# A change to a kernel

A Trainium2 kernel in raw Bass. Each change is traced through the code before it is run; then its result is given, and at the end why.

## The inputs

From the reference program:

~~~python
D_MODEL = 1024
BATCH = 1
SEQ = 1024
DEPTH = 1
DEC_BATCH = 8
DEC_SEQ = 1
PAST_LEN = 4096
PAGE_SIZE = 128
N_GROUPS = 4
W_GRP = D_MODEL // N_GROUPS
HEAD_DIM = 64
H_A = W_GRP // HEAD_DIM
H_C = W_GRP // HEAD_DIM
H_M = 4
HEAD_DIM_M = W_GRP // H_M
G_B = 4
GB_DIM = W_GRP // G_B
CHUNK = 128
QBLK = 128
C_PAIRS = ((128, 1), (512, 4), (2048, 16))
C_WIN = 2048
N_MEM = 256
N_BUCKETS = 32
MAX_DIST = 2048
CONV_W = 3
D_FF = ((8 * D_MODEL // 3 + 127) // 128) * 128
FORGET_BIAS_MEAN = 2.0
EPS = 1e-6
NEG = -1e30
PROJ_WIDTHS = (W_GRP, W_GRP, W_GRP, H_A, W_GRP, W_GRP, W_GRP, W_GRP, W_GRP, W_GRP)
D_IN = sum(PROJ_WIDTHS)
kernel_name = 'hybrid_fox_sgu_dilated_mem_decoder_step'
_drawn_inputs = setup_inputs
def setup_inputs(seed: int = 0) -> dict:
    key = jax.random.key(seed)
    ks = iter(jax.random.split(key, 40))
    def nrm(shape, scale=1.0):
        return scale * jax.random.normal(next(ks), shape, jnp.float32)
    n_pages = PAST_LEN // PAGE_SIZE
    n_used = DEC_BATCH * n_pages
    n_pool = n_used + (n_used + 3) // 4
    cw = min(C_WIN, PAST_LEN)
    page_table = jax.random.permutation(next(ks), n_pool)[:n_used].reshape(DEC_BATCH, n_pages).astype(jnp.int32)
    return {
        'x_prompt': nrm((BATCH, SEQ, D_MODEL)),
        'x_sample': nrm((DEC_BATCH, DEC_SEQ, D_MODEL)),
        'mem_prompt': nrm((BATCH, N_MEM, D_MODEL)),
        'cache_a_k': nrm((DEPTH, n_pool, PAGE_SIZE, H_A, HEAD_DIM)),
        'cache_a_v': nrm((DEPTH, n_pool, PAGE_SIZE, H_A, HEAD_DIM)),
        'cache_a_logf': jax.nn.log_sigmoid(FORGET_BIAS_MEAN + nrm((DEPTH, n_pool, PAGE_SIZE, H_A))),
        'cache_c_k': nrm((DEPTH, DEC_BATCH, cw, H_C, HEAD_DIM)),
        'cache_c_v': nrm((DEPTH, DEC_BATCH, cw, H_C, HEAD_DIM)),
        'cache_mem_k': nrm((DEPTH, DEC_BATCH, N_MEM, H_M, HEAD_DIM_M)),
        'cache_mem_v': nrm((DEPTH, DEC_BATCH, N_MEM, H_M, HEAD_DIM_M)),
        'state_ffn_conv': nrm((DEPTH, DEC_BATCH, CONV_W - 1, 2 * D_FF)),
        'page_table': page_table,
        'norm_mix': 1.0 + nrm((DEPTH, D_MODEL), 0.02),
        'w_in': nrm((DEPTH, D_MODEL, D_IN), D_MODEL ** -0.5),
        'b_forget': FORGET_BIAS_MEAN + nrm((DEPTH, H_A), 0.5),
        'qk_gain': 1.0 + nrm((DEPTH, 6, HEAD_DIM), 0.02),
        'w_spatial': nrm((DEPTH, G_B, CHUNK, CHUNK), CHUNK ** -0.5),
        'b_spatial': 1.0 + nrm((DEPTH, G_B, CHUNK), 0.1),
        'rel_bias': nrm((N_BUCKETS, H_C), 0.1),
        'norm_mem': 1.0 + nrm((DEPTH, D_MODEL), 0.02),
        'w_mem_kv': nrm((DEPTH, D_MODEL, 2 * W_GRP), D_MODEL ** -0.5),
        'norm_out': 1.0 + nrm((DEPTH, D_MODEL), 0.02),
        'w_out': nrm((DEPTH, D_MODEL, D_MODEL), D_MODEL ** -0.5),
        'norm_ffn': 1.0 + nrm((DEPTH, D_MODEL), 0.02),
        'w_up': nrm((DEPTH, D_MODEL, 2 * D_FF), D_MODEL ** -0.5),
        'conv_w': nrm((DEPTH, CONV_W, 2 * D_FF), CONV_W ** -0.5),
        'conv_b': nrm((DEPTH, 2 * D_FF), 0.02),
        'w_down': nrm((DEPTH, D_FF, D_MODEL), D_FF ** -0.5),
    }
def setup_inputs(seed=0):
    import zlib
    import numpy as np
    out = dict(_drawn_inputs(seed))
    spreads = {}
    factors = {'norm_mix': 2.825,
     'norm_mem': 2.837,
     'norm_out': 3.573,
     'norm_ffn': 2.936,
     'conv_b': 5.106}
    for name, (base, spread) in spreads.items():
        noise = np.random.default_rng([zlib.crc32(name.encode()), seed]).standard_normal(out[name].shape)
        drawn = base * np.exp(spread * noise) if base else spread * noise
        out[name] = jnp.asarray(drawn.astype(out[name].dtype))
    for name, factor in factors.items():
        out[name] = (out[name] * factor).astype(out[name].dtype)
    return out
~~~

## The kernel

This version passes the check below. Parts that the changes do not touch are left out, as marked.

~~~python
import math
import numpy as np
import concourse.bass as bass
from concourse import mybir
from concourse.alu_op_type import AluOpType as ALU
from contextlib import ExitStack
P = 128
DM, SEQ, NSAMP, NMEM = 1024, 1024, 8, 256
COLS = NSAMP + SEQ
KC = DM // P
NT = SEQ // P
WG, HD, NH = 256, 64, 4
# ... lines 13 to 61 left out
for _n, _w in (("id", P), ("one", P), ("u", P), ("lm", 3), ("dm", 32), ("e8", 32), ("rs", 32)):
# ... lines 63 to 72 left out
def build(nc, t):
# ... lines 74 to 78 left out
    with ctx:
# ... lines 80 to 143 left out
        vst, o2 = at("vst", [P, 2, NT, 2 * HD + 2], f32, o2)
        nm, o2 = at("nm", [P, 2, 3], f32, o2)
        rc, o2 = at("rc", [P, 2, 2], f32, o2)
# ... lines 147 to 156 left out
        pts, o2 = at("pts", [P, 2, NT, P], f32, o2)
# ... lines 158 to 236 left out
        ps = ctx.enter_context(nc.psum_tensor("ps", [P, 8, 512], f32))
# ... lines 238 to 245 left out
        ident, ones, ustr = cv("id"), cv("one"), cv("u")
# ... lines 247 to 261 left out
        def S(name):
            if name not in sems:
                sems[name] = ctx.enter_context(nc.semaphore(name))
            return sems[name]
# ... lines 266 to 272 left out
        bank = {k: (6 if k[1] == "S" else prompt_no[k] % 4) for k in units}
# ... lines 274 to 283 left out
        def rows(k):
            return NSAMP if k[1] == "S" else P
        def xwhere(i):
            c0, w = ((516, NMEM), (0, 516), (516, 516))[i // 8]
            return slice(c0, c0 + w), w, i % 8, 1 if i < 8 else 0
        def xslot(i):
            return x7[:, i % 7, 0:xwhere(i)[1]]
        def xsem(i):
            return S(f"x_ld{i % 7}")
        def xtotal(i):
            return 16 * (i // 7 + 1)
        POS = {5: 0, 0: 1, 1: 2, 2: 3, 3: 4, 4: 5}
        WAT = [WID[b] for b in (5, 0, 1, 2, 3, 4)]
        def prev_in_bank(k):
            same = [m for m in units[:UI[k]] if bank[m] == bank[k]]
            return same[-1] if same else None
        def dve_last(k):
            return max([DI[m] + 1 for m in dve_units if UI[m] <= UI[k]], default=0)
        def zdst(k):
            if k[1] == "S":
                a, w = BLK[k[0]]
                return zs[:, a:a + min(w, 512)]
            return zo[:, prompt_no[k] % 4, :]
        def chunk_turns():
            turns = {u: [] for u in range(-1, NU)}
            for b in range(1, 5):
                for kc in range(KC):
                    turns[UI[(b - 1, kc if kc < 4 else 7)]].append(POS[b] * KC + kc)
            return turns
        CT = chunk_turns()
        CT_load = {u: [q + 4 for q in CT[u] if q + 4 < 6 * KC] for u in range(NU)}
        n_out = {0: 2, 1: 1, 2: 1, 3: 2, 4: 2, 5: 2}
        NKP = 48
        k_room = {u: 0.0 for u in range(NU)}
        for u_, (b_, t_) in enumerate(units):
            if UI[(0, 6)] <= u_ < UI[(4, 6)]:
                k_room[u_] = max(0.0, (5.6, 2.8, 5.6, 5.6, 5.6)[b_] - (2.2, 0.4, 1.0, 2.2, 1.4)[b_] - 0.67 * len(CT[u_])
                                 - (1.2 if t_ == 6 else 0.0))
        K_AT = {u: [] for u in range(NU)}
        acc_, n_ = 0.0, 0
        for u_ in range(NU):
            acc_ += k_room[u_]
            while n_ < NKP and acc_ * NKP >= (n_ + 1) * sum(k_room.values()) * 0.999:
                K_AT[u_].append(n_)
                n_ += 1
        assert n_ == NKP
        BIAS_PART = {units[units.index((0, 5)) + 1 + q]: q for q in range(4)}
        K_ASK = {u: [n + 4 for n in K_AT.get(u - 1, ()) if n + 4 < NKP] for u in range(NU)}
        NKA = NSAMP * PAGES // 4
        kpool = t["cache_a_k"].rearrange("o n p h e -> (o n) p (h e)")
        vrows = t["cache_a_v"].rearrange("o n (p r) h e -> (o n p) (r h e)", r=4)
        lfpool = t["cache_a_logf"].rearrange("o n p h -> (o n) (p h)")
        o_ka = t["o_ka"]; o_va = t["o_va"]; o_kc = t["o_kc"]; o_vc = t["o_vc"]; o_mk = t["o_mk"]; o_mv = t["o_mv"]
        def load_pages(sp, pool, seq, group, slot, pages=range(4), dst=ring, sem="ring_ld"):
            for j in pages:
                page = sp.value_load(ptab[0:1, bass.ds(seq * PAGES + (group * 4 + j), 1)], min_val=0, max_val=NPOOL - 1)
                sp.dma_start(dst[32 * j:32 * j + 32, slot, :, :].rearrange("p r c -> p (r c)"),
                             pool[bass.ds(page, 1)].rearrange("o (p r) c -> p (o r c)", r=4))\
                    .then_inc(S(f"{sem}{slot}"), 16)
        def ck_rows(cache, c, b0):
            if c == 0:
                v = cache[0, b0:b0 + 4, 1920:2048]
            elif c == 1:
                v = cache[0, b0:b0 + 4, 1536:1917:4]
            else:
                v = cache[0, b0:b0 + 4, 0:1521:16]
            return v.rearrange("b r h e -> r b (h e)")
        CROWS = [128, 96, 96]
        cm = [(DIL, c, b0) for b0 in (0, 4) for c in range(3)] + [(MEMG, c, b0) for b0 in (0, 4) for c in range(2)]
        NCM = len(cm)
        def cm_load(sp, dst, i, sem, key):
            g, c, b0 = cm[i]
            if g == DIL:
                src = ck_rows(t["cache_c_" + key], c, b0)
                n = CROWS[c]
            else:
                src = t["cache_mem_" + key][0, b0:b0 + 4, c * P:(c + 1) * P].rearrange("b r h e -> r b (h e)")
                n = P
            sp.dma_start(dst[0:n], src).then_inc(sem, 16)
        HEADS = [(ATT, hh) for hh in range(NH)] + [(MEMG, 0), (MEMG, 2)] + [(DIL, hh) for hh in range(NH)]
        PAIR = [0, 0, 1, 1, 2, 3, 4, 4, 5, 5]
        PAIR_GROUP = [ATT, ATT, MEMG, MEMG, DIL, DIL]
        STEPS = len(HEADS) * NT
        VCOL = [slice(0, HD + 1), slice(HD + 1, 2 * HD + 2)]
        DORD = [4, 5, 6, 7, 0, 1, 2, 3]
        S3_, S1_, S2_, S4_, A11_, A12_, A22_ = range(7)
        PROD = [("P1", 0)]
        for p in range(FT):
            PROD += [("P5", p), ("P6", p), ("P2", p), ("P7", p)] + ([("P1", p + 1)] if p + 1 < FT else []) \
                + [("P4", p), ("P3", p)]
        p_no = {x: n + 1 for n, x in enumerate(PROD)}
        NPROD = len(PROD)
        slotX, slotY, slotW, slotF = [0], [1], [2], [3]
        for p in range(FT):
            slotX.append(slotF[p]); slotY.append(slotW[p]); slotW.append(slotX[p]); slotF.append(slotY[p])
        GRAN = [((0, 1), f, f + 4) for f in (0, 4, 8, 12)] + [((d,), 16, FT) for d in (0, 1)] \
            + [((d,), a, b) for d in range(2, KC) for a, b in ((0, 8), (8, 15), (15, FT))]
        NG = len(GRAN)
        g_end = {d: max(n for n in range(NG) if d in GRAN[n][0]) for d in range(KC)}
        XT = [7, 6, 5, 4, 3, 2, 1, 0, "S"]
        SX = {0: 0, 2: 1, 3: 2, 1: 3}
        qdil = oN[:, :, WG:2 * WG]
        OCOL = {ATT: 0, DIL: WG, MEMG: 3 * WG}
        ALTERNATE = [7, 0, 6, 1, 5, 2, 4, 3]
        PREP_TWO = {0: "k0", 2: "k1", 4: "q1", 6: "q0"}
        PREP_MEM = {0: "k0", 3: "q0", 6: "q1"}
        def two(H):
            return HEADS[H][0] != MEMG
        def prep_piece(H, s):
            if H + 1 >= len(HEADS):
                return None
            return (PREP_TWO if two(H + 1) else PREP_MEM).get(s)
        def gcol(H, r0):
            return ssx[r0:r0 + HD, 11 + HEADS[H][0]:12 + HEADS[H][0]]
        def nblk(g):
            return qtile(g) + 1 if two(g // NT) else 4
        def qtile(g):
            H, s = divmod(g, NT)
            return s if not two(H) else ALTERNATE[s] if H + 1 < len(HEADS) else NT - 1 - s
        big_to = [0]
        for g_ in range(STEPS):
            big_to.append(big_to[-1] + (nblk(g_) > 4))
        FIRST = {"k0": 4, "k1": 5, "q1": 6, "q0": 7}
        prep_list = [(H, p) for H in range(len(HEADS)) for p in ((PREP_TWO if two(H) else PREP_MEM).values() if H else FIRST)]
        PN = {k: i + 1 for i, k in enumerate(prep_list)}
        NVA = NSAMP * PAGES // 4
        NV = NVA + NCM
        def vset(k):
            if k < NVA:
                return k // 8, k % 8 == 0, k % 8 == 7
            i = k - NVA
            ends = (3, 6, 8, 10)
            n = next(x for x in range(4) if i < ends[x])
            return 8 + n, i in (0, 3, 6, 8), i + 1 == ends[n]
        VA, VM = 28, 40
        M0, C0 = 4 * NT, 6 * NT
        v_step = [4 + k for k in range(VA)] + [M0 + (k - VA) * 16 // (VM - VA) for k in range(VA, VM)] + \
            [C0 + (k - VM) * 25 // (NV - VM) for k in range(VM, NV)]
        for k_ in range(32, NVA):
            v_step[k_] = max(v_step[k_], M0 + 6)
        V_AT = {}
        for k_, g_ in enumerate(v_step):
            V_AT.setdefault(g_, []).append(k_)
        def v_total(k):
            return 16 * (k // 4 + 1)
        def k_total(n):
            return 64 * (n // 4 + 1) if n < NKA else 64 * (NKA // 4) + 16 * ((n - NKA) // 4 + 1)
        SET_END = {}
        for k_ in range(NV):
            if vset(k_)[2]:
                SET_END[v_step[k_]] = SET_END.get(v_step[k_], []) + [(vset(k_)[0], k_)]
        K_STEP = {1 + 2 * i: NKP + i for i in range(NKA - NKP)}
        GMAX = [(0, 0, 16, 7, 256), (0, 16, 32, 1, 0), (1, 0, 32, 1, 0), (2, 0, 32, 1, 0)]
        TURN_MAX = {1: 0, 33: 1, 46: 2, 57: 3}
        SEND_MAX = {2: 0, 34: 1, 47: 2, 59: 3}
        CMK_AT = {35 + 2 * i + (2 if i >= 6 else 0): i for i in range(NCM)}
        block = ctx.enter_context(nc.Block())
        @block.sync
        def _(sp):
            sp.dma_start(prm_a[:, :], t["prm"][:, 0:PR["gain"][1]]).then_inc(S("prm_ld"), 16)
            def w_load(q):
                b, kc = divmod(q, KC)
                b -= 1
                src = t["w_in"][0, kc * P:(kc + 1) * P, BLK[b][0]:BLK[b][0] + WID[b]] if b >= 0 else \
                    t["w_mem"][0, kc * P:(kc + 1) * P, :]
                if q >= 4:
# ... lines 450 to 485 left out
            def pair(x, hp):
                return x[:, hp * P:(hp + 1) * P].rearrange("(t p) c -> p t c", p=P)
            def qk_load(hp):
                grp, par = PAIR_GROUP[hp], hp % 2
                nk = 2 if grp == MEMG else NT
                qd, kd = (qst0, kst0) if hp == 0 else (qst[:, par], kst[:, par])
                sp.dma_start(qd[:, :, :], pair(scr_q[grp], hp % 2)).then_inc(S(f"qk_ld{par}"), 16)
                sp.dma_start(kd[:, 0:nk, :], pair((o_ka, o_kc, o_mk)[grp], hp % 2)).then_inc(S(f"qk_ld{par}"), 16)
# ... lines 494 to 545 left out
            def v_load(hp):
                grp, par = PAIR_GROUP[hp], hp % 2
                nk = 2 if grp == MEMG else NT
                c = (hp % 2) * P
                src = (o_va, o_vc, o_mv)[grp][:, c:c + 2 * HD].rearrange("(t p) e -> p t e", p=P)
                sp.dma_start(vst[:, par, 0:nk, 1:1 + 2 * HD], src).then_inc(S(f"v_ld{par}"), 16)
# ... lines 552 to 631 left out
            def piece(p, half, q4):
# ... lines 633 to 636 left out
            def sums_load(p):
                if p:
                    sp.wait_ge(S("s_raw"), 16 * p)
                sp.dma_start(raw(p, S3_), piece(p, 1, 1)).then_inc(S("s_raw"), 16)
            def plain_load(p):
                if p:
                    sp.wait_ge(S("w_raw"), 48 * p)
                sp.dma_start(raw(p, A11_), piece(p, 0, 1)).then_inc(S("w_raw"), 16)
                sp.dma_start(raw(p, A12_), piece(p, 0, 0)).then_inc(S("w_raw"), 16)
                sp.dma_start(raw(p, A22_), piece(p, 1, 0)).then_inc(S("w_raw"), 16)
# ... lines 647 to 728 left out
            def wait(self, name, c):
                if c > self.cur.get(name, 0):
                    self.cur[name] = c
                    self.eng.wait_ge(S(name), c)
# ... lines 733 to 758 left out
        def _(pe):
# ... lines 760 to 812 left out
            def prep(H, piece):
                hp, i = PAIR[H], int(piece[1])
                src = (qst if piece[0] == "q" else kst)[:, hp % 2]
                bank_ = 3
                if hp == 0:
                    src = qst0 if piece[0] == "q" else kst0
                if H == 0:
                    bank_ = FIRST[piece]
                T_.wait(f"qk_ld{hp % 2}", 32 * (hp // 2 + 1))
                if H > 0 and (H, piece) != (1, "k0"):
                    T_.wait("p_lo", PN[(H, piece)] - 1)
                nb = 2 if piece == "k0" and not two(H) else 4
# ... lines 825 to 827 left out
            for u, k in enumerate(units):
                b, tt = k
                pk = prev_in_bank(k)
                if k == units[NU - 1]:
# ... lines 832 to 835 left out
                    for piece in FIRST:
                        prep(0, piece)
# ... lines 838 to 862 left out
                if tt == NT - 1 or (b == 5 and tt == 1):
                    pe.wait_ge(S("w_used"), (POS[b] + 1) * KC)
                    pe.sem_inc(S("z_done"), 1)
                if k == (5, 0):
                    stats(0)
                if k == (0, "S"):
                    stats(1)
                    page_transposes()
                if k == (0, 2):
                    stats(2)
                if k == (0, 4):
                    page_sums()
                if k == (2, 1):
                    pe.wait_ge(S("forget"), 3)
                    pe.wait_ge(S("lft_cp"), 4)
                    pe.matmul(ps[:, 7, 0:32], ustr, lf[:, 0:32], start=True, stop=False)
                    pe.matmul(ps[:, 7, 0:32], ones, npre[:, :], start=False, stop=True).then_inc(S("csum_pe"), 1)
                if k == (2, 3):
                    pe.wait_ge(S("forget"), 4)
                    pe.transpose(ps[0:32, 7, 64:64 + P], fb[:, 0:32], ident).then_inc(S("csum_pe"), 1)
                if b == 2 and tt not in ("S", 0, 1):
                    sgu(tt - 2)
                if k == (3, "S"):
                    sgu(6)
                if k == (3, 0):
                    sgu(7)
            def slot_free(g):
                if g >= 2:
                    T_.wait("s_nm" if two((g - 2) // NT) else "s_exp", g - 1)
            def qk(g):
                H, s = divmod(g, NT)
                W = P * nblk(g)
                if s == 1 and two(H):
                    T_.wait("p_lo", PN[(H, "q0")])
                if s == 4 and not two(H):
                    T_.wait("p_lo", PN[(H, "q1")])
                if s == 0:
                    T_.wait("p_lo", PN[(H, "q1" if two(H) else "q0")])
                    if HEADS[H][0] == ATT:
                        T_.wait(f"c_ld{H % 2}", 16 * (H // 2 + 1))
                        T_.wait("q_ones", H % 2 + 1)
                    else:
                        T_.wait("q_ones", H % 2 + 3)
                slot_free(g)
                if g in (48, 60):
                    T_.wait("gmax", 3 if g == 48 else 4)
                if g == 58:
                    T_.wait("mx", 4)
                p, bank_ = H % 2, 2 * (g % 2)
                if two(H):
                    q0 = qtile(g) * P
                    for c in range(0, W, 512):
                        w = min(512, W - c)
                        out = ps[:, bank_ + c // 512, 0:w]
                        pe.matmul(out, qhl[:, p, q0:q0 + P], khh[:, p, c:c + w], start=True, stop=False)
                        i = pe.matmul(out, q1c[0:HD + 2, p, q0:q0 + P], klc[:, p, c:c + w], start=False, stop=True)
                else:
                    q_ = qhl if s < 4 else q1c
                    for a in range(2):
                        q0, c = a * 512 + (s % 4) * P, a * NMEM
                        out = ps[:, bank_, c:c + NMEM]
                        pe.matmul(out, q_[:, p, q0:q0 + P], khh[:, p, c:c + NMEM], start=True, stop=False)
                        i = pe.matmul(out, q_[0:HD + 2, p, q0:q0 + P], klc[:, p, c:c + NMEM], start=False, stop=True)
                i.then_inc(S("s_qk"), 1)
            def tp(g):
                nb = nblk(g)
                T_.wait("s_exp", g + 1)
                T_.wait("s_eva", g)
                for j in range(min(nb, 4)):
                    i = pe.transpose(ps[:, 4, j * P:(j + 1) * P], lg[:, g % 2, j * P:(j + 1) * P], ident)
                i.then_inc(S("s_tpa"), 1)
                if nb > 4:
                    T_.wait("s_evb", big_to[g])
                    for j in range(4, nb):
                        i = pe.transpose(ps[:, 5, (j - 4) * P:(j - 3) * P], lg[:, g % 2, j * P:(j + 1) * P], ident)
                    i.then_inc(S("s_tpb"), 1)
            def pv_(g):
                H, s = divmod(g, NT)
                hp, nb = PAIR[H], nblk(g)
                T_.wait(f"v_ld{hp % 2}", 16 * (hp // 2 + 1))
                T_.wait("dve_set", 7)
                T_.wait("s_eva", g + 1)
                T_.wait("s_evb", big_to[g + 1])
                T_.wait("s_o", g)
                for j in range(nb):
                    if two(H):
                        i = pe.matmul(ps[:, 6, 0:HD + 1], pts[:, g % 2, j, :], vst[:, hp % 2, j, VCOL[H % 2]],
                                      start=(j == 0), stop=(j == nb - 1))
                    else:
                        a, m = divmod(j, 2)
                        i = pe.matmul(ps[:, 6, a * (HD + 1):(a + 1) * (HD + 1)], pts[:, g % 2, j, :], vst[:, hp % 2, m, VCOL[a]],
                                      start=(m == 0), stop=(m == 1))
                i.then_inc(S("s_pv"), 1)
            def v_sum(k):
                n, first, final = vset(k)
                T_.wait("dve_set", 7)
                T_.wait(f"vr_ld{k % 4}", v_total(k))
                T_.wait("e_act", 1 if k < 32 else 2 if k < NVA else 3 if n < 10 else 4)
                if first:
                    T_.wait("acc_cp", n)
                for q in range(4):
                    if k < NVA:
                        e_, v = sA[:, k // 8, 4 * (k % 8) + q, :], vring[:, k % 4, q, :]
                    else:
                        grp, c, b0 = cm[k - NVA]
                        nk = CROWS[c] if grp == DIL else P
                        e_, v = (sC if grp == DIL else sM)[0:nk, c, b0 + q, :], vring[0:nk, k % 4, q, :]
                    m = pe.matmul(ps[32 * q:32 * q + NH, 7, 0:WG], e_, v, start=first, stop=final)
                m.then_inc(S("v_used"), 1)
            pe.wait_ge(S("dve_z"), len(dve_units))
            pe.wait_ge(S("act_z"), NU)
            pe.wait_ge(S("q_ones"), 1)
            def turn(x):
                tt = XT[x]
                T_.wait("o_scaled", x + 1)
                if x < 2:
                    T_.wait("s_nm", STEPS - 1 + x)
                if x == 2:
                    T_.wait("den_cp", 1)
                    T_.wait("s_o", STEPS)
                if x == 4:
                    T_.wait("s_eva", STEPS)
                if x > 2:
                    T_.wait("o_lo", (1, 2, 3, 5, 6, 8)[x - 3])
                r = NSAMP if tt == "S" else P
                for j in range(KC):
                    src = oS[:, j // 2, (j % 2) * P:(j % 2 + 1) * P] if tt == "S" else oN[:, tt, j * P:(j + 1) * P]
                    m = pe.transpose(OBANK(x, r)[:, j // 4, j % 4, :], src, ident[0:r, 0:r])
                m.then_inc(S("ot_pe"), 1)
            for g in range(STEPS + 3):
                if 0 <= g - 2 < STEPS:
                    tp(g - 2)
                H, s = divmod(g, NT)
                piece = prep_piece(H, s)
                if piece:
                    prep(H + 1, piece)
                if g < STEPS:
                    qk(g)
                mine = V_AT.get(g, ())
                late = [k for k in mine if any(vset(n)[1] for n in mine if n <= k)]
                for k in mine:
                    if k not in late:
                        v_sum(k)
                if g == STEPS - 6:
                    T_.wait("acc_cp", NSET)
                    T_.wait("esum", 3)
                    for x in range(3):
                        for h in range(NH):
                            m = pe.matmul(ps[0:NSAMP, 7, 8 * x + h:8 * x + h + 1], small[:, x, 32 + h:64:NH], ones[:, 0:1],
                                          start=True, stop=True)
                    m.then_inc(S("samp_pe"), 1)
                if 0 <= g - 3 < STEPS:
                    pv_(g - 3)
                for k in late:
                    v_sum(k)
                if g in TURN_MAX:
                    i = TURN_MAX[g]
                    grp, a, b, bank_, c0 = GMAX[i]
                    T_.wait("pm", i + 1)
                    T_.wait("s_nm", g)
                    pe.transpose(ps[0:b - a, bank_, c0:c0 + P], small[:, grp, a:b], ident).then_inc(S("mx_pe"), 1)
                if g in SEND_MAX:
                    i = SEND_MAX[g]
                    grp, a, b, bank_, c0 = GMAX[i]
                    T_.wait("mx", i + 1)
                    T_.wait("s_nm", g)
                    pe.matmul(ps[:, bank_, c0 + P:c0 + P + b - a], mxb[0:b - a, :], ident[0:b - a, 0:b - a], start=True, stop=True)\
                        .then_inc(S("mx_pe"), 1)
                if STEPS - 1 <= g < STEPS + 1:
                    turn(g - STEPS + 1)
            def product(par, lhs_hi, lhs_lo, rhs_hi, rhs_lo, nk, before=None):
                for n in range(nk):
                    kc = n
                    if before:
# ... lines 1037 to 1173 left out
        def _(act):
# ... lines 1175 to 1284 left out
            def hi(H, piece):
                T_.wait("p_tp", PN[(H, piece)])
                i, p = int(piece[1]), H % 2
                if not two(H):
                    for a in range(2):
                        r0 = a * HD
                        if piece[0] == "q":
# ... lines 1292 to 1300 left out
                if piece[0] == "q":
                    z = ps[r0:r0 + HD, 3 if H else FIRST[piece], 0:512]
                    act.activation(qhl[0:HD, p, c], z, ACT.Copy, scale=gcol(H, r0))
                    m = act.activation(q1c[0:HD, p, c], z, ACT.Copy, scale=gcol(H, r0))
                else:
                    z = ps[r0:r0 + HD, 3 if H else FIRST[piece], 0:512]
# ... lines 1307 to 1321 left out
            def eva(g):
# ... lines 1323 to 1325 left out
                act.activation(pts[:, g % 2, 0:nb, :].rearrange("p b c -> p (b c)"), ps[:, 4, 0:nb * P],
# ... lines 1327 to 1359 left out
            for piece in FIRST:
                hi(0, piece)
            act.activation(fb[:, 0:1], fb[:, 0:1], ACT.Exp)
            for g in range(STEPS + 4):
# ... lines 1364 to 1368 left out
                piece = prep_piece(H, s)
                if piece:
                    hi(H + 1, piece)
                if g >= STEPS - 4:
                    T_.wait("s_o", g - 3)
# ... lines 1374 to 1390 left out
                if 36 <= g < 52:
                    T_.wait("ob_ld", 16)
                    T_.wait("dve_set", 7)
                    T_.wait("s_o", 4 * NT)
                    o_square((0, 2)[(g - 36) // 8], (g - 36) % 8)
                if 52 <= g < 60:
                    T_.wait("s_o", 6 * NT)
# ... lines 1398 to 1576 left out
        def _(dve):
            chain = [0]
            def link(ins):
                chain[0] += 1
                ins.then_inc(S("dve_chain"), 1)
                dve.wait_ge(S("dve_chain"), chain[0])
# ... lines 1583 to 1648 left out
            def k_mul(n):
                kv = ring[:, n % 4]
                dve.tensor_tensor(kv, kv, qb[:, n // 8:n // 8 + 1, :].broadcast_to([P, 4, WG]), ALU.mult).then_inc(S("dve_chain"), 1)
# ... lines 1652 to 1784 left out
            for u, k in enumerate(units):
# ... lines 1786 to 1789 left out
                def granule(n):
# ... lines 1791 to 1793 left out
                    dve.wait_ge(S("dve_chain"), multiplied[n])
# ... lines 1795 to 1834 left out
                    for t7 in (6,):
                        gate(t7)
                if b == 2 and tt not in ("S", 0, 1, 2):
                    gate(tt - 3)
                if k == (3, "S"):
                    gate(5)
                if k == (3, 1):
                    gate(7)
                if k == (4, 5):
                    early_softmax()
            def lo(H, piece):
                T_.wait("p_hi", PN[(H, piece)])
                i, p = int(piece[1]), H % 2
                if not two(H):
                    for a in range(2):
                        r0 = a * HD
                        if piece[0] == "q":
                            q_, c = q1c if i else qhl, slice(a * 512, (a + 1) * 512)
                            m = dve.scalar_tensor_tensor(out=q_[HD:P, p, c], in0=ps[r0:r0 + HD, 3, 0:512], scalar=gcol(H, r0),
                                                         in1=q_[0:HD, p, c].bitcast(f32), op0=ALU.mult, op1=ALU.subtract)
                        else:
                            c = slice(a * NMEM, (a + 1) * NMEM)
                            m = dve.tensor_tensor(klc[0:HD, p, c], ps[r0:r0 + HD, 3, 0:NMEM], khh[0:HD, p, c].bitcast(f32),
                                                  ALU.subtract)
                    m.then_inc(S("p_lo"), 1)
                    return
                c, r0 = slice(i * 512, i * 512 + 512), p * HD
                if piece[0] == "q":
                    m = dve.scalar_tensor_tensor(out=qhl[HD:P, p, c], in0=ps[r0:r0 + HD, 3 if H else FIRST[piece], 0:512],
                                                 scalar=gcol(H, r0), in1=qhl[0:HD, p, c].bitcast(f32),
                                                 op0=ALU.mult, op1=ALU.subtract)
                else:
                    m = dve.tensor_tensor(klc[0:HD, p, c], ps[r0:r0 + HD, 3 if H else FIRST[piece], 0:512], khh[0:HD, p, c].bitcast(f32),
                                          ALU.subtract)
                m.then_inc(S("p_lo"), 1)
            dve.wait_ge(S("z_done"), NU)
            lo(0, "k0")
            lo(0, "k1")
            finish_norm(pending)
            lo(0, "q1")
            lo(0, "q0")
            dve.memset(vst.rearrange("p a t e -> p (a t) e")[:, :, 0:2 * HD + 2:2 * HD + 1], 1.0).then_inc(S("dve_set"), 1)
            dve.memset(sso[:, :], 1.0)
            dve.memset(sC[:, :, :, :], NEG)
            dve.wait_ge(S("p_lo"), 4)
            dve.memset(ps[:, 7, 0:WG], 0.0).then_inc(S("dve_set"), 1)
            dve.wait_ge(S("ob_out0"), 64)
            dve.wait_ge(S("ob_out1"), 64)
            dve.wait_ge(S("crow_dram"), 64)
            def score(g):
                H, s = divmod(g, NT)
                grp, hh = HEADS[H]
                W = P * nblk(g)
                T_.wait("s_qk", g + 1)
                if two(H):
                    if grp == ATT:
                        T_.wait("toeA_ld", 16)
                        bias_ = toeA[:, 0:W][:, ::-1]
                    else:
                        T_.wait(f"toeC_ld{hh % 2}", 16 * (hh // 2 + 1))
                        bias_ = toeC[:, hh % 2, 0:W][:, ::-1]
                    if g >= 2:
                        T_.wait("s_tpa", g - 1)
                        T_.wait("s_tpb", big_to[g - 1])
                    dve.tensor_tensor_reduce(out=lg[:, g % 2, 0:W], in0=SBANK(g % 2)[:, 0:W], in1=bias_, scale=-1.0,
                                             scalar=3.0e38, op0=ALU.add, op1=ALU.min, accum_out=nm[:, g % 2, 0:1])\
                        .then_inc(S("s_nm"), 1)
                else:
                    T_.wait("s_exp", g - 1)
                    dve.tensor_reduce(out=nm[:, g % 2, 1:3], in_=SBANK(g % 2)[:, 0:W].rearrange("p (a c) -> p a c", a=2), axis=AX.X,
                                      op=ALU.max, negate=True).then_inc(S("s_nm"), 1)
            def evb(g):
                nb = nblk(g)
                if nb > 4:
                    T_.wait("s_tpb", big_to[g + 1])
                    T_.wait("s_pv", g - 1)
                    dve.tensor_copy(pts[:, g % 2, 4:nb, :].rearrange("p b c -> p (b c)"),
                                    ps[:, 5, 0:(nb - 4) * P]).then_inc(S("s_evb"), 1)
            def out(g):
                grp, hh = HEADS[g // NT]
                T_.wait("s_pv", g + 1)
                col = OCOL[grp] + hh * HD
                if two(g // NT):
                    one, o0 = ((0, 1), (HD, 0))[(g // NT) % 2]
                    dve.reciprocal(rc[:, g % 2, 0:1], ps[:, 6, one:one + 1]).then_inc(S("dve_chain"), 1)
                    chain[0] += 1
                    T_.wait("dve_chain", chain[0])
                    dve.tensor_scalar(oN[:, qtile(g), col:col + HD], ps[:, 6, o0:o0 + HD], rc[:, g % 2, 0:1],
                                      None, ALU.mult).then_inc(S("s_o"), 1)
                else:
                    z = ps[:, 6, 1:1 + 2 * HD].rearrange("p (a e) -> p a e", a=2)
                    dve.reciprocal(rc[:, g % 2, :], ps[:, 6, 0:2 * HD + 2:2 * HD + 1]).then_inc(S("dve_chain"), 1)
                    chain[0] += 1
                    T_.wait("dve_chain", chain[0])
                    dve.tensor_tensor(oN[:, qtile(g), col:col + 2 * HD].rearrange("p (a e) -> p a e", a=2), z,
                                      rc[:, g % 2, :].unsqueeze(2).broadcast_to([P, 2, HD]), ALU.mult).then_inc(S("s_o"), 1)
            def cm_dot(i):
                grp, c, b0 = cm[i]
                nk = CROWS[c] if grp == DIL else P
                kv = ring[0:nk, i % 4]
                T_.wait("qb_ld", 32 if grp == DIL else 48)
                T_.wait(f"ring_ld{i % 4}", k_total(NKA + i))
                link(dve.tensor_tensor(kv, kv, (qdil if grp == DIL else qb)[0:nk, b0:b0 + 4, :], ALU.mult))
                dst = (sC if grp == DIL else sM)[0:nk, c, b0:b0 + 4, :]
                dve.tensor_reduce(out=dst, in_=kv.rearrange("p b (h e) -> p (b h) e", e=HD), axis=AX.X, op=ALU.add)\
                    .then_inc(S("k_used"), 1)
            def dil_bias():
                T_.wait("k_used", NKA + 6)
                for c in range(3):
                    nk = CROWS[c]
                    m = dve.tensor_tensor(sC[0:nk, c], sC[0:nk, c], bsamp[0:nk, c:c + 1, :].broadcast_to([nk, 8, NH]),
                                          ALU.add)
                link(m)
            def w_out(d):
                dve.wait_ge(S(f"wgt_ld{d % 2}"), 16 * (d // 2 + 1))
                g = gain[:, 2, :].unsqueeze(2).broadcast_to([P, KC, P])
                dve.tensor_tensor(wost(d)[:, :, :], wost(d)[:, :, :], g, ALU.mult).then_inc(S("wo_gain"), 1)
            def w_out_lo(d):
                dve.wait_ge(S("wo_hi"), d + 1)
                dve.tensor_tensor(wolo[:, d % 2], wost(d)[:, :, :], woh(d).bitcast(f32), ALU.subtract)\
                    .then_inc(S("wo_split"), 1)
            def scale_early(tt):
                T_.wait("rs_o", 2)
                dve.tensor_scalar(oN[:, tt, 0:WG], oN[:, tt, 0:WG], rso[:, tt:tt + 1], None, ALU.mult)
                v = oN[:, tt, 2 * WG:4 * WG].rearrange("p (g c) -> p g c", g=2)
                dve.tensor_tensor(v, v, rso[:, 8 + tt:24 + tt:8].unsqueeze(2).broadcast_to([P, 2, WG]), ALU.mult)
            def scale_last(x):
                tt = XT[x]
                T_.wait("rs_o", 3 if x < 2 else 4 if x < 5 else 5)
                dve.tensor_scalar(oN[:, tt, WG:2 * WG], oN[:, tt, WG:2 * WG], rso[:, 24 + tt:25 + tt], None, ALU.mult)\
                    .then_inc(S("o_scaled"), 1)
            u_, v_ = zs[:, BLK[2][0]:BLK[2][0] + WG], zs[:, BLK[2][0] + WG:BLK[2][0] + 2 * WG]
            def by_head(ap):
                return ap.rearrange("p (h e) -> p h e", e=HD)
            def bc(ap):
                return ap.unsqueeze(2).broadcast_to([8, NH, HD])
            def sample_gate():
                link(dve.tensor_tensor(by_head(prod8[:, 1, :]), by_head(v_), bc(pv("w00", 8)), ALU.mult))
                link(dve.tensor_tensor(by_head(prod8[:, 1, :]), by_head(prod8[:, 1, :]), bc(pv("b0", 8)), ALU.add))
                dve.tensor_tensor(oS[:, 2, :], prod8[:, 1, :], u_, ALU.mult).then_inc(S("oS"), 1)
                dve.wait_ge(S("oS"), 1)
            def sample_out(g):
                dve.wait_ge(S("acc_ld"), 16 * 12)
                if g == 0:
                    link(dve.tensor_tensor(acc8[:, 0:2], acc8[:, 0:2], acc8[:, 2:4], ALU.add))
                    link(dve.tensor_tensor(acc8[:, 0], acc8[:, 0], acc8[:, 1], ALU.add))
                    dve.wait_ge(S("en_act"), 2)
                    dve.wait_ge(S("den_cp"), 1)
                acc = (acc8[:, 0] if g == 0 else accx[:, g - 1]).rearrange("p h e -> p (h e)")
                pos, vv = ((0, zs[:, 512:768]), (1, zs[:, BLK[4][0]:BLK[4][0] + WG]), (3, None))[g]
                den, en = small[0:8, g, 148:152], small[0:8, g, 136:140]
                dd, rd = small[0:8, g, 140:144], small[0:8, g, 144:148]
                if g < 2:
                    link(dve.tensor_tensor(dd, den, en, ALU.add))
                    link(dve.reciprocal(rd, dd))
                    link(dve.tensor_tensor(by_head(prod8[:, 0, :]), by_head(vv), bc(en), ALU.mult))
                    link(dve.tensor_tensor(prod8[:, 0, :], prod8[:, 0, :], acc, ALU.add))
                    dve.tensor_tensor(by_head(oS[:, pos, :]), by_head(prod8[:, 0, :]), bc(rd), ALU.mult)\
                        .then_inc(S("oS"), 1)
                    dve.wait_ge(S("oS"), g + 2)
                else:
                    link(dve.reciprocal(rd, den))
                    dve.tensor_tensor(by_head(oS[:, pos, :]), by_head(acc), bc(rd), ALU.mult).then_inc(S("oS"), 1)
            def turn_lo(x):
                r = NSAMP if XT[x] == "S" else P
                dve.wait_ge(S("o_hi"), x + 1)
                dve.tensor_tensor(ocols(hlo, x), OBANK(x, r), ocols(hhi, x).bitcast(f32), ALU.subtract).then_inc(S("o_lo"), 1)
            for g in range(STEPS + 3):
                H, s = divmod(g, NT)
                if 0 <= g - 2 < STEPS:
                    evb(g - 2)
                if g < STEPS:
                    score(g)
                piece = prep_piece(*divmod(g - 1, NT)) if g else None
                if piece:
                    lo((g - 1) // NT + 1, piece)
                if g in K_STEP:
                    n = K_STEP[g]
                    T_.wait(f"ring_ld{n % 4}", k_total(n))
                    k_mul(n)
                if g - 1 in K_STEP:
                    n = K_STEP[g - 1]
                    T_.wait("dve_chain", multiplied[n])
                    k_sum(n)
                if g >= 3:
                    out(g - 3)
                if g in TURN_MAX:
                    column_max(TURN_MAX[g])
                if g in SEND_MAX:
                    max_copy(SEND_MAX[g])
                if g == 2:
                    subtract_a(0)
                if g == 32:
                    forget_bias(1)
                    maxima(0, 4, 8)
                if g == 35:
                    subtract_a(1)
                    new_weight(0)
                if g in CMK_AT:
                    cm_dot(CMK_AT[g])
                if g == 45:
                    dil_bias()
                    new_key(1)
                    maxima(1, 0, 8)
                if g == 56:
                    T_.wait("k_used", NKA + NCM)
                    maxima(2, 0, 8)
                if g == 48:
                    subtract_cm(1)
                    new_weight(1)
                if g == 60:
                    subtract_cm(2)
                if g == 54:
                    key_sums(0)
                if g == 55:
                    key_sums(1)
                if g == 63:
                    key_sums(2)
                if g in (56, 57):
                    w_out(g - 56)
                if g == 59:
                    sample_gate()
                if 68 <= g < 76:
                    scale_early(g - 68)
                if g == STEPS - 3:
                    T_.wait("samp_pe", 1)
                    dve.tensor_copy(small[0:8, :, 148:152], ps[0:8, 7, 0:24].rearrange("p (g h) -> p g h", h=8)[:, :, 0:NH])\
                        .then_inc(S("den_cp"), 1)
                if g == 75:
                    T_.wait("s_pv", 8 * NT)
                    w_out_lo(0)
                if g == STEPS - 2:
                    for x in range(2):
                        scale_last(x)
                if STEPS < g:
                    turn_lo(g - STEPS - 1)
            for x in range(2, 5):
                scale_last(x)
            dve.wait_ge(S("s_nm"), STEPS)
            dve.wait_ge(S("s_pv"), STEPS)
            w_out_lo(1)
            for x in range(5, 8):
                scale_last(x)
            sample_out(0)
            turn_lo(2)
            turn_lo(3)
            sample_out(1)
            sample_out(2)
            for x in range(4, 8):
                turn_lo(x)
            dve.wait_ge(S("rs_o"), 6)
            dve.wait_ge(S("oS"), 4)
            dve.tensor_tensor(oS[:, :, :], oS[:, :, :], rso[0:8, 32:36].unsqueeze(2).broadcast_to([8, 4, WG]), ALU.mult)\
                .then_inc(S("o_scaled"), 1)
            turn_lo(8)
            def c2(ap):
                return ap.rearrange("p (b c) -> p b c", b=2)
            def slot2(s):
                return ps[:, 2 * s:2 * s + 2, 0:HC]
            def add_x(d):
                if d == KC - 1:
                    dve.wait_ge(S("o_used"), KC)
                else:
                    dve.wait_ge(S("out_pe"), d + 1)
                dve.wait_ge(S("pre_ld"), 48) if d < 3 else dve.wait_ge(S("mid_ld"), 96)
                e = x2[:, XP[DORD[d]], :]
                if d < 2:
                    for ch, cs in enumerate(OPART):
# ... lines 2103 to 2259 left out
            for c in range(FT):
# ... lines 2261 to 2279 left out
                else:
                    dve.wait_ge(S("ms_cp"), 1)
                    dve.reciprocal(rstd_bc[:, 0:KC + 1], rstd_bc[:, 0:KC + 1]).then_inc(S("stat"), 1)
# ... lines 2283 to 2489 left out
~~~

## The check

Each version is built for the chip and then run in the instruction-level simulator with its race detector on. The run must end, and the outputs must be finite and agree with the reference within bounds. A version can fail by a data race, a semaphore race, a deadlock, NaN or inf, wrong values, a read of memory that it has not written, or a refusal by the build. The simulator fills memory that was never written with NaN and refuses most reads of bytes that still belong to an earlier tile.

## Change 1, to the kernel above

~~~diff
--- before.py
+++ after.py
@@ -364,6 +364,7 @@
         PAIR = [0, 0, 1, 1, 2, 3, 4, 4, 5, 5]
         PAIR_GROUP = [ATT, ATT, MEMG, MEMG, DIL, DIL]
         STEPS = len(HEADS) * NT
+        PV0 = (0, 256)
         VCOL = [slice(0, HD + 1), slice(HD + 1, 2 * HD + 2)]
         DORD = [4, 5, 6, 7, 0, 1, 2, 3]
         S3_, S1_, S2_, S4_, A11_, A12_, A22_ = range(7)
@@ -943,14 +944,16 @@
                 T_.wait("dve_set", 7)
                 T_.wait("s_eva", g + 1)
                 T_.wait("s_evb", big_to[g + 1])
-                T_.wait("s_o", g)
+                if g >= 2:
+                    T_.wait("s_o", g - 1)
+                o0 = PV0[g % 2]
                 for j in range(nb):
                     if two(H):
-                        i = pe.matmul(ps[:, 6, 0:HD + 1], pts[:, g % 2, j, :], vst[:, hp % 2, j, VCOL[H % 2]],
+                        i = pe.matmul(ps[:, 6, o0:o0 + HD + 1], pts[:, g % 2, j, :], vst[:, hp % 2, j, VCOL[H % 2]],
                                       start=(j == 0), stop=(j == nb - 1))
                     else:
                         a, m = divmod(j, 2)
-                        i = pe.matmul(ps[:, 6, a * (HD + 1):(a + 1) * (HD + 1)], pts[:, g % 2, j, :], vst[:, hp % 2, m, VCOL[a]],
+                        i = pe.matmul(ps[:, 6, o0 + a * (HD + 1):o0 + (a + 1) * (HD + 1)], pts[:, g % 2, j, :], vst[:, hp % 2, m, VCOL[a]],
                                       start=(m == 0), stop=(m == 1))
                 i.then_inc(S("s_pv"), 1)
             def v_sum(k):
@@ -1915,15 +1918,16 @@
                 T_.wait("s_pv", g + 1)
                 col = OCOL[grp] + hh * HD
                 if two(g // NT):
-                    one, o0 = ((0, 1), (HD, 0))[(g // NT) % 2]
+                    one, o0 = PV0[g % 2] + (g // NT) % 2 * HD, PV0[g % 2] + 1 - (g // NT) % 2
                     dve.reciprocal(rc[:, g % 2, 0:1], ps[:, 6, one:one + 1]).then_inc(S("dve_chain"), 1)
                     chain[0] += 1
                     T_.wait("dve_chain", chain[0])
                     dve.tensor_scalar(oN[:, qtile(g), col:col + HD], ps[:, 6, o0:o0 + HD], rc[:, g % 2, 0:1],
                                       None, ALU.mult).then_inc(S("s_o"), 1)
                 else:
-                    z = ps[:, 6, 1:1 + 2 * HD].rearrange("p (a e) -> p a e", a=2)
-                    dve.reciprocal(rc[:, g % 2, :], ps[:, 6, 0:2 * HD + 2:2 * HD + 1]).then_inc(S("dve_chain"), 1)
+                    o0 = PV0[g % 2]
+                    z = ps[:, 6, o0 + 1:o0 + 1 + 2 * HD].rearrange("p (a e) -> p a e", a=2)
+                    dve.reciprocal(rc[:, g % 2, :], ps[:, 6, o0:o0 + 2 * HD + 2:2 * HD + 1]).then_inc(S("dve_chain"), 1)
                     chain[0] += 1
                     T_.wait("dve_chain", chain[0])
                     dve.tensor_tensor(oN[:, qtile(g), col:col + 2 * HD].rearrange("p (a e) -> p a e", a=2), z,
~~~

### Trace

1. The diff, hunk by hunk.
 - Hunk 1 adds the constant `PV0 = (0, 256)`, two column offsets selected by step parity.
 - Hunk 2 (PE, `pv_`) replaces `T_.wait("s_o", g)` by `if g >= 2: T_.wait("s_o", g - 1)`. The output moves from `ps[:, 6, 0:HD + 1]` to `ps[:, 6, o0:o0 + HD + 1]`. The two-head form moves from `a * (HD + 1)` to `o0 + a * (HD + 1)`. Bank 6 and semaphore `s_o` are touched.
 - Hunk 3 (DVE, `out`) moves the reads of bank 6 by the same offset: `one`, `o0`, `z`, and the strided reciprocal operand.

2. Column arithmetic for the `two(H)` form. For g=0 (H=0), `one` was 0 and `o0` was 1; now they are 0+0=0 and 0+1-0=1. For g=1 (H=0), they are 256 and 257, and PE writes 256:321. For g=8 (H=1), the old pair was (HD, 0) = (64, 0); now `one`=0+64=64 and `o0`=0+1-1=0. For g=9 they are 320 and 256. `VCOL[1]` is 65:130 of `vst`; its ones column is 129, since the memset steps by 129 from 0, so the denominator lands at relative column 64. These agree. The operator precedence `(g // NT) % 2 * HD` reads as ((g//NT)%2)*64, as needed.

3. Column arithmetic for the MEMG form, e.g. g=33. PE writes 256:321 and 321:386. DVE reads `z` at 257:385 and denominators at 256:386 with step 129, so 256 and 385. The two head blocks are [one | 64 values] and [64 values | one], so this agrees. Column 386 is below 512, so each output stays in one bank. Each operand is PE to PSUM or DVE from PSUM in fp32, with at most one PSUM tensor input per DVE instruction. The legality question closes here.

4. Do the starting matmuls of one half destroy the other half's partial sum? `start=True` clears the written bits of the whole bank in the written quadrants. PE takes steps in order, and the matmuls of `pv_(g - 1)` are all issued before those of `pv_(g)`. The Trainium skill's TensorE page states that MATMULs start and complete in program order. No group is open when the next begins. In the MEMG form j=0,1 finish a=0 before j=2,3 start a=1. The PSUM page says that only bits are cleared, not data, so the finished half keeps its values. No wrong sums arise here.

5. Same-column reuse: does `pv_(g)` overwrite `out(g - 2)`'s operand? `T_.wait("s_o", g - 1)` is met after g-1 increments, i.e. `out(0)` to `out(g - 2)`. For g=2 it needs 1, which is `out(0)`. For g=40 it needs 39, which is `out(38)`. For g=79 it needs 78, which is `out(77)`. The increment sits on the last read of bank 6 in each `out`, and the preceding reciprocal has its own `dve_chain` wait. The byte-level reuse is closed by that line. For g=0 and 1 no `s_o` wait is needed for the bytes: g=1 uses 256:321, the earlier projection users of bank 6 are finished by PE's `pe.wait_ge(S("dve_z"), len(dve_units))` and `pe.wait_ge(S("act_z"), NU)`, and the readers of `prep(0, "q1")` in bank 6 by `T_.wait("dve_set", 7)`, whose memset follows DVE's wait `p_lo >= 4`.

6. Bank-level access: can PE write bank 6 while DVE reads it? PE issues `pv_(g)` in its loop trip g+3. DVE issues `out(g - 1)` in trip g+2, after `evb(g)`, `score(g + 2)` and any `lo`. The old wait `s_o >= g` held PE until `out(g - 1)` had read bank 6. The new one holds it only until `out(g - 2)`. Another wait that PE passes before `pv_(g)` could still impose the order, so each is tested with g=9 (PE trip 12, DVE trip 11 holds `out(8)`).
 - `tp(10)`: `s_exp >= 11` and `s_eva >= 10`. The exponential of step 10 depends on `score(10)`, in DVE trip 10. `out(8)` comes later.
 - `tp(10)`, if nb > 4: `s_evb` at `big_to[10]`, covering `evb(9)` at most. That is the first item of DVE trip 11, before `out(8)`.
 - `prep(2, "q1")` in trip 12 (s=4; H+1=2 is MEMG, whose table has keys 0, 3, 6) does not occur. In trip 11 (s=3) `q0` waits for `k0`'s `lo`, which is earlier.
 - `qk(12)`: `slot_free` waits `s_nm >= 11`, i.e. `score(10)`. `out(8)` is later.
 - `pv_(9)`: `s_pv`-side data through `s_eva >= 10`, and `s_evb` at `big_to[10]`, again before `out(8)`; `s_o >= 8` means `out(7)`.
 - `v_sum`: `vr_ld`, `e_act`, and at a set start `acc_cp`. The mid-set calls bring no edge from `out(8)`.
 Nothing in the printed PE waits reaches `out(8)`.

7. The opposite direction: does DVE wait for `pv_(9)` before `out(8)`? `out(8)` waits `s_pv >= 9`, met by `pv_(0)` to `pv_(8)`. `pv_(9)` is the tenth. So `out(8)` reading bank 6 columns 0:65 and `pv_(9)` writing bank 6 columns 256:321 have no order in either direction. Both cover all 128 partitions, hence every quadrant.

8. Does a column distance of 256 excuse it? The PSUM page says that a TensorE write and a VectorE read in one bank and quadrant collide even at disjoint columns, that the hardware does not arbitrate, and that guarding must be by bank, not address. `ps` is `[P, 8, 512]` f32, so columns 0 and 256 of index 6 are the same 2 KiB bank. The offset does not separate the accesses.

9. First trips: `pv_(0)` in PE trip 3 has no other reader. `pv_(1)` in PE trip 4 has no `s_o` wait. Its other waits include `s_eva >= 2`, `s_evb` at `big_to[2]` (=1, `evb(0)` in DVE trip 2), `qk(4)`'s `s_nm >= 3`, i.e. `score(2)`, and `prep(1, "q1")`'s `p_lo >= 6`, i.e. `lo(1, "k1")`, which DVE issues in trip 3 before `out(0)`. `out(0)` is in DVE trip 3, after `score(3)`. PE is therefore free to write columns 256:321 while DVE runs the reciprocal or `tensor_scalar` of `out(0)`. The exposure begins at g=1 and recurs on through g=79, where only `out(77)` is awaited and `out(78)` may still read.

10. Remaining users of the removed order. `turn(2)` still waits `s_o >= STEPS`. `pts` slot reuse goes by `s_pv`, as in `evb`'s `T_.wait("s_pv", g - 1)`, which is unaffected. `rc[:, g % 2]` is written and read only on DVE. The relaxed wait removes an edge and adds none, so no cycle is created. `s_o` and `s_pv` keep one increment per step.

11. Weighing. Columns, accumulation groups and same-byte reuse all hold. What fails is the bank rule: from `pv_(1)` against `out(0)` onwards, a TensorE write and a VectorE read of bank 6 in the same quadrants are unordered. The lost order is present on every schedule; the actual overlap depends on timing, though it has nearly eighty chances. No deadlock, illegal operand or uninitialised read competes with it. The forecast is a PSUM bank conflict between `pv_(g)` and `out(g - 1)`, with a remaining chance that only byte overlap is caught.

Verdict before the run: it fails with a data race (chance of passing: 17 in 100).

### Result

The version failed with a data race.

~~~text
PsumBankConflict: PSUM bank conflict (core 0): DVE READ(ps) and the earlier PE WRITE(ps) both use PSUM bank 6, partitions 0-31, and nothing orders them: the earlier instruction is PE instruction #1269 and engine DVE is only synchronized with PE instructions through #1253.
Prior Instruction I-4997 :  PE Matmult out=[dt.float32@ps_set+3328:[[4096, 128], [1, 65]]] in=[dt.float32@vst_96_set:[[2080, 128], [1, 65]], dt.float32@pts_108_set+1024:[[2048, 128], [1, 128]]] start_tensor_calc=True stop_tensor_calc=True tile_size=(128, 128) tile_position=(0, 0)  update:S[s_pv]++1
Current Instruction I-17166 : DVE Reciprocal wait:S[s_pv]>=1 out=[dt.float32@rc_98_set:[[4, 128], [1, 1]]] in=[dt.float32@ps_set+3072:[[4096, 128], [1, 1]]]  update:S[dve_chain]++1
~~~

## Why change 1 failed

Another version passed the same check. Against the failing version (the hunks that bear on the fault; 4 others are left out):

~~~diff
--- before.py
+++ after.py
@@ -944,16 +943,14 @@
                 T_.wait("dve_set", 7)
                 T_.wait("s_eva", g + 1)
                 T_.wait("s_evb", big_to[g + 1])
-                if g >= 2:
-                    T_.wait("s_o", g - 1)
-                o0 = PV0[g % 2]
+                T_.wait("s_o", g)
                 for j in range(nb):
                     if two(H):
-                        i = pe.matmul(ps[:, 6, o0:o0 + HD + 1], pts[:, g % 2, j, :], vst[:, hp % 2, j, VCOL[H % 2]],
+                        i = pe.matmul(ps[:, 6, 0:HD + 1], pts[:, g % 2, j, :], vst[:, hp % 2, j, VCOL[H % 2]],
                                       start=(j == 0), stop=(j == nb - 1))
                     else:
                         a, m = divmod(j, 2)
-                        i = pe.matmul(ps[:, 6, o0 + a * (HD + 1):o0 + (a + 1) * (HD + 1)], pts[:, g % 2, j, :], vst[:, hp % 2, m, VCOL[a]],
+                        i = pe.matmul(ps[:, 6, a * (HD + 1):(a + 1) * (HD + 1)], pts[:, g % 2, j, :], vst[:, hp % 2, m, VCOL[a]],
                                       start=(m == 0), stop=(m == 1))
                 i.then_inc(S("s_pv"), 1)
             def v_sum(k):
~~~

Change 1 alternates the `pv_` output between columns 0 and 256 and relaxes `T_.wait("s_o", g)` to `T_.wait("s_o", g - 1)`, with no `s_o` wait for g below 2. Both halves lie in bank 6, since `ps` is `[P, 8, 512]` f32.

The message gives a PE write at 3328 = 6·512 + 256, the output of `pv_(1)`. The DVE Reciprocal reads 3072 = 6·512 and waits `s_pv>=1`, which is `out(0)`. That wait orders only `pv_(0)`. DVE is synchronized with PE through #1253, while the write is #1269. In the other direction `pv_(1)` no longer waits for `out(0)`. In the passing kernel `T_.wait("s_o", g)` held it until `out(g - 1)` had read the bank.

The deciding rule is in the message and in the Trainium skill's PSUM page: two engines in one bank and quadrant must be ordered, even at disjoint columns. The repair's `T_.wait("s_o", g)` cures the fault. Removing `PV0` restores the old columns, which alone would not order anything. Moving `out(g - 3)` before `lo` only changes DVE's order, and `out` still runs once per step.

A chip would be harmed if the accesses overlap in time: the PSUM page measures error 1004 and wrong data for such pairs. This was not run on a chip.

The trace in hindsight. Steps 6 to 8 decided it, and step 9 names the reported pair `pv_(1)` and `out(0)`.

Step 6 is false in "H+1=2 is MEMG" and "does not occur". `HEADS[2]` is ATT, so `PREP_TWO` applies and `prep(2, "q1")` runs in trip 12. It waits for `lo(2, "k1")`, which DVE issues in trip 11 before `out(8)`, so the conclusion stands. Its "In trip 11 (s=3) `q0` waits" is false too: `PREP_TWO` has no key 3.

Step 9's "`big_to[2]` (=1, `evb(0)` in DVE trip 2)" holds: `ALTERNATE` makes `nblk(0)` 8 and `nblk(1)` 1. The single matmul of `pv_(1)` is the one in the message, with both start and stop set.

The result settles the doubt whether the checker works by bank or by bytes for two engines in PSUM: by bank and quadrant.

To carry over. When a change splits one PSUM bank into column halves and relaxes the reader-to-writer wait, check whether TensorE can write one half while VectorE reads the other; disjoint columns of one bank and quadrant still need ordering.
